# A change to a kernel

A Trainium2 kernel in raw Bass for eight cores. Each change is traced through the code before it is run; then its result is given, and at the end why.

## The inputs

From the reference program:

~~~python
D_MODEL = 4096
BATCH = 1
SEQ = 8192
DEPTH = 1
PLE_DIM = 256
HEAD_DIM = 64
ATTN_WIDTH = D_MODEL // 2
N_Q_HEADS = ATTN_WIDTH // HEAD_DIM
GQA_GROUP = 8
N_KV_HEADS = N_Q_HEADS // GQA_GROUP
KV_WIDTH = N_KV_HEADS * HEAD_DIM
WINDOW = 128
BLOCK = 128
POOL_WINDOWS = (2, 4, 8, 16)
N_POOL_GROUPS = 4
POOL_WIDTH = D_MODEL // 2
POOL_GROUP_DIM = POOL_WIDTH // N_POOL_GROUPS
IN_WIDTH = ATTN_WIDTH + 2 * KV_WIDTH + POOL_WIDTH + 2 * D_MODEL
D_FF = 11008
CONV_WIDTH = 3
RMS_EPS = 1e-6
MASK_VALUE = -1e30
kernel_name = "hybrid_swa_sink_pool_convffn_ple"
def setup_inputs(seed: int = 0) -> dict:
    key = jax.random.key(seed)
    ks = jax.random.split(key, 24)
    f32 = jnp.float32
    def w(k, shape, fan_in):
        return jax.random.normal(k, shape, f32) * (fan_in ** -0.5)
    def gain(k, n):
        return 1.0 + 0.05 * jax.random.normal(k, (DEPTH, n), f32)
    return {
        "x": jax.random.normal(ks[0], (BATCH, SEQ, D_MODEL), f32),
        "p": jax.random.normal(ks[1], (DEPTH, BATCH, SEQ, PLE_DIM), f32),
        "norm_mix_pre": gain(ks[2], D_MODEL),
        "w_in": w(ks[3], (DEPTH, D_MODEL, IN_WIDTH), D_MODEL),
        "attn_sinks": jax.random.normal(ks[4], (DEPTH, N_Q_HEADS), f32),
        "w_pool": w(ks[5], (DEPTH, N_POOL_GROUPS, POOL_GROUP_DIM, POOL_GROUP_DIM), POOL_GROUP_DIM),
        "pool_scale": 1.0 + 0.1 * jax.random.normal(ks[6], (DEPTH, POOL_WIDTH), f32),
        "w_branch_attn": w(ks[7], (DEPTH, ATTN_WIDTH, D_MODEL), ATTN_WIDTH),
        "w_branch_pool": w(ks[8], (DEPTH, POOL_WIDTH, D_MODEL), POOL_WIDTH),
        "w_out": w(ks[9], (DEPTH, D_MODEL, D_MODEL), D_MODEL),
        "norm_mix_post": gain(ks[10], D_MODEL),
        "norm_ffn_pre": gain(ks[11], D_MODEL),
        "w_up": w(ks[12], (DEPTH, D_MODEL, 2 * D_FF), D_MODEL),
        "conv_w": w(ks[13], (DEPTH, CONV_WIDTH, 2 * D_FF), CONV_WIDTH),
        "conv_b": 0.01 * jax.random.normal(ks[14], (DEPTH, 2 * D_FF), f32),
        "w_down": w(ks[15], (DEPTH, D_FF, D_MODEL), D_FF),
        "norm_ffn_post": gain(ks[16], D_MODEL),
        "norm_ple_gate": gain(ks[17], D_MODEL),
        "w_ple_gate": w(ks[18], (DEPTH, D_MODEL, D_MODEL), D_MODEL),
        "w_ple": w(ks[19], (DEPTH, PLE_DIM, D_MODEL), PLE_DIM),
        "norm_ple_post": gain(ks[20], D_MODEL),
    }
~~~

## The kernel

This version passes the check below. Parts that the changes do not touch are left out, as marked.

~~~python
import numpy as np
from contextlib import ExitStack
import concourse.bass as bass
import concourse.mybir as mybir
from concourse.bass_utils import run_bass_kernel_spmd
F32 = mybir.dt.float32
BF16 = mybir.dt.bfloat16
AF = mybir.ActivationFunctionType
ALU = mybir.AluOpType
D = 4096
NCH = 32
DFF = 11008
NFF = 86
TOK = 1024
NE = 1026
NP = 342
HALO = 134
NH = TOK + HALO
# ... lines 19 to 31 left out
NRES = 76
NDIR = 33
XP = 256
XROW = XP + TOK
NSTREAM = NFF - NRES
def kf(ks, f):
    return [(k, f) for k in ks]
K32 = list(range(32))
K16 = list(range(16))
def up_order():
    return list(range(NRES, NFF)) + list(range(NDIR)) + list(range(NDIR, NRES))
def down_order(g):
    fresh = list(range(NDIR, NRES))
    back = [32] + list(range(16, 32)) + list(range(16))
    stream = list(range(NRES, NFF))
    out = []
    if g == 0:
        out += fresh
        for i, k in enumerate(back):
            out.append(k)
            if i % 3 == 1 and stream:
                out.append(stream.pop(0))
    else:
        for i, k in enumerate(fresh + back):
            out.append(k)
            if i % 7 == 4 and stream:
# ... lines 58 to 64 stand in the diff
POS3 = {c: i for i, c in enumerate(P3)}
def plans():
    p = {}
    p["wk"] = kf(K32, 0) + kf(K32, 1)
    p["wu"] = sum((kf(K32, f) for f in range(16)), [])
    p["wq"] = sum((kf(K32, f) for f in range(16)), [])
    p["wga"] = sum((kf(K32, f) for f in range(32)), [])
    p["wgp"] = sum((kf(K32, f) for f in range(32)), [])
    p["wba"] = sum((kf(K16, f) for f in range(32)), [])
    p["wbp"] = sum((kf(K16, f) for f in range(32)), [])
    p["wpool"] = sum((kf(range(4), f) for f in range(16)), [])
    p["wout"] = [(k, f) for k in K32 for f in (0, 1)] + sum((kf(K32, f) for f in range(2, 32)), [])
    uo = up_order()
    p["wup"] = [(k, f) for k in P1 for f in (uo[0], NFF + uo[0])] + \
        sum((kf(K32, i) + kf(K32, NFF + i) for i in uo[1:]), [])
# ... lines 80 to 86 stand in the diff
BLOCKS = {"wdnh": 4, "wpl0": 6, "wpl": 2}
def nblocks(name):
    return BLOCKS.get(name, 8)
def slab_table():
    seq, at, pos = [], {}, {}
    def seg(key, name, n):
        at.setdefault(key, len(seq))
        p0 = pos.get(name, 0)
        pos[name] = p0 + n
        seq.extend((name, p0 + i) for i in range(n))
# ... lines 97 to 114 left out
        seg(("yp", f), "wbp", 2)
    seg(("o", 0), "wout", 8)
    for f in range(2, 32):
# ... lines 118 to 126 stand in the diff
        seg(("pg", f), "wg", 4)
        seg(("pl", f), "wpl", 1)
    at["end"] = len(seq)
    return seq, at
def GATE_ORDER(f):
    return ("ga", "ya", "gp", "yp") if f > 0 else ("ga", "gp", "yp", "ya")
def bank_table():
    out, n, alt = {}, [0, 0], [0]
    def put(key, p=None):
        if p is None:
# ... lines 137 to 139 left out
        out[key] = (p, n[p])
# ... lines 141 to 162 left out
    for j in range(NFF):
# ... lines 164 to 167 left out
SLABS, AT = slab_table()
GRP = bank_table()
def end_of(key):
    n = {"k": 4, "u": 4, "pw": 2, "q": 4, "ga": 4, "gp": 4, "ya": 2, "yp": 2, "pg": 4, "pl": 1, "dn": 22, "up": 8,
         "o": 4}[key[0]]
    if key in (("o", 0), ("o", 1)):
# ... lines 174 to 179 stand in the diff
        return None
    at_ = {2: 0, 4: 1, 7: 2, 10: 3, 12: 4, 15: 5, 18: 6, 20: 7, 23: 8}
    u = at_.get(12 * (f % 2) + t)
    return None if u is None else 9 * (f // 2 - 1) + u
UNITS = 72
def unit(n):
# ... lines 186 to 191 stand in the diff
    xs = list(range(8, 20)) + list(range(21, 27))
    ahead = [("x", i, s, ("pe", o0 + 8 + 5 * i)) for i, s in enumerate(xs)]
    chain = [("r", 10 + i, 28 + i, ("pe", u0)) for i in range(8)]
    free = []
    for i in range(19):
        if 2 <= i < 10:
            free.append((P1[i] % 8, ("x", i)))
        if i < 18:
            free.append((xs[i], ("h", i)))
        else:
            free += [(free[0][0], ("x", i)), (free[1][0], ("h", i))]
    late = [(w, i) for i in range(18, 32) for w in "rx"]
# ... lines 204 to 252 stand in the diff
    for n, (w, j) in enumerate(late):
        assert n < j
        beside.append((w, j, home[n], ("x", n)))
        if w == "r":
            home[j] = home[n]
    return ahead, chain, beside
# ... lines 259 to 264 stand in the diff
        put(("xh", c), c % 9)
    for c in range(30):
        put(("mg", c), c)
# ... lines 268 to 273 left out
    for k in down_order(0):
        if k < NDIR:
            put(("ah", k), k)
    for w, i, s, f in pass2_loads():
# ... lines 278 to 284 left out
def build_nc():
    nc = bass.Bass("TRN2", target_bir_lowering=False, dynamic_dma_scratch_size=4096)
    P = plans()
    uo = up_order()
    do = [down_order(g) for g in range(16)]
    def din(name, shape, dt=F32):
        return nc.dram_tensor(name, list(shape), dt, kind="ExternalInput").ap()
    def dscr(name, shape, dt=F32):
        return nc.dram_tensor(name, list(shape), dt, kind="Internal").ap()
    xT = din("xT", [NCH, 128, XROW])
    xhal_d = din("xhal", [128, 96])
    pT_in = din("pT", [2, 128, TOK])
    wd = {n: din(n, [len(b) // nblocks(n), 128, 128 * nblocks(n)]) for n, b in P.items()}
    wv_d = din("wv", [8, 128, 1024])
    gains_d = din("gains", [128, 6 * NCH])
# ... lines 300 to 309 left out
    R2_d = dscr("r2_scr", [NCH, 128, TOK])
# ... lines 311 to 314 left out
    st = ExitStack()
    with st:
        def sb(name, shape, dt):
            return st.enter_context(nc.sbuf_tensor("sb_" + name, list(shape), dt))
        def sem(name):
            return st.enter_context(nc.semaphore("s_" + name))
# ... lines 321 to 333 left out
        rstd_b = sb("rstd_b", [128, NH], F32)
# ... lines 335 to 337 left out
        ps = st.enter_context(nc.psum_tensor("ps", [128, 8, 512], F32))
        def av(off, n, dt):
            nb = n * (4 if dt == F32 else 2)
            assert off % 4 == 0 and nb % 4 == 0 and off + nb <= ARENA, (off, nb)
            v = arena[:, off // 2:(off + nb) // 2]
            return v.bitcast(F32) if dt == F32 else v
        def avs(off, count, n, dt):
            nb = n * (4 if dt == F32 else 2)
            return [av(off + i * nb, n, dt) for i in range(count)]
# ... lines 347 to 350 left out
        O_AT = SZ_H0
        at = avs(O_AT, 16, NE, BF16)
# ... lines 353 to 360 left out
        Et = avs(O_E, 3, 1024, BF16)
        Ex = av(O_E + 6144, 16, BF16)
        rt = avs(O_E + 6208, 2, 512, F32)
        nt = avs(O_E + 6208 + 4096, 2, 512, F32)
        O_SG = O_E + 6208 + 8192
        SGA = [av(O_T, NE, F32), av(O_V, NE, F32)]
        SGP = [av(O_SG, NE, F32), av(O_V + 4104, NE, F32)]
        MST = avs(O_E, 2, NE, BF16)
        mask = av(O_SG + 4104, 2048, BF16).rearrange("p (a b) -> p a b", a=2)
        atall = arena[:, O_AT // 2:O_AT // 2 + 16 * NE].rearrange("p (c n) -> p c n", c=16)
        xh = avs(O_AT, 9, NH, F32)
        sqh = avs(O_AT + 9 * NH * 4, 2, NH, F32)
        acch = av(O_AT + 11 * NH * 4, NH, F32)
        wvt = avs(O_AT + 55808, 8, 1024, BF16)
        vraw = avs(O_E, 5, 512, F32)
        kraw = av(O_E + 10240, NH, F32)
        ut = av(O_AT, NU, F32)
        su = avs(O_AT + NU * 4, 2, NU, F32)
        mx = avs(O_AT + 3 * NU * 4, 6, NE, BF16)
        merged = avs(0, NCH, NE, BF16)
        O_S = NCH * SZ_E
        slot1 = avs(O_S, 28, NE, F32)
# ... lines 383 to 385 left out
        sq1 = avs(O_S + 27 * SL, 2, TOK, BF16)
        h1p = avs(0, NCH, NE, BF16)
        h1 = [h1p[POS1[c]] for c in range(NCH)]
        h1all = arena[:, 0:NCH * NE].rearrange("p (c n) -> p c n", c=NCH)
        late1 = [av((8 + i) * SL, NE, F32) for i in range(8)]
        O_AH = NRES * 2048
        ah = avs(0, NRES, TOK, BF16)
        ug = avs(O_AH, 2, NE, F32)
        cv = avs(O_AH + 2 * SL, 2, TOK, F32)
        gact = avs(O_AH + 2 * SL + 8192, 2, TOK, BF16)
        aout = avs(O_AH + 2 * SL + 12288, 2, TOK, BF16)
        slot = avs(0, 45, TOK, F32)
        ring = avs(38 * 4096, 6, TOK, BF16)
# ... lines 399 to 408 stand in the diff
        r3slots, _ = pass3_slots()
        r3s = [slot[s] for s in r3slots]
        L1, L2, L3 = pass1_loads(), pass2_loads(), pass3_loads()
        X1 = {i: slot1[s] for part in L1 for w, i, s, f in part if w == "x"}
# ... lines 413 to 419 stand in the diff
        RR3.update({i: slot[s] for part in L3 for w, i, s, f in part if w == "r"})
        s_w = sems("slab_in", N_BF)
        s_wv = sems("wv_in", 4)
# ... lines 423 to 430 left out
        s_rst2 = sems("r2_out", 2)
        s_ao = sems("a_out", 2)
        s_ring = sems("ring_in", 6)
# ... lines 434 to 436 left out
        s_pe = sem("slab_used")
# ... lines 438 to 452 left out
        s_sig = sem("sigmoid_act")
        s_rcopy = sem("r_copy_act")
        s_rsq = sem("r_square_act")
        s_lastsq = sem("last_square_act")
# ... lines 457 to 469 left out
        s_x = sem("x_dve")
# ... lines 471 to 475 left out
        s_acc = sem("acc_dve")
        s_free = sems("set_read", 2)
        s_pair = sems("pair_read", 4)
        def s3(ap):
            return ap.rearrange("p (h n) -> p h n", h=3)
        def s2(ap):
            return ap.rearrange("p (h n) -> p h n", h=2)
        def set_done(e, key):
            p, n = GRP[key]
            e.wait_ge(s_free[p], n)
        def bank3(key):
            return 3 * GRP[key][0]
        def psum3(key, w=NP):
            return ps[:, bank3(key):bank3(key) + 3, 0:w]
        PAIR, npair = {}, [0, 0, 0, 0]
# ... lines 491 to 499 stand in the diff
        for f in range(3):
            put_pair(("p", f), 3)
# ... lines 502 to 504 left out
        def psum2(key):
            q = PAIR[key][0]
            return ps[:, 2 * q:2 * q + 2, :]
# ... lines 508 to 514 stand in the diff
        XST = {(p, i): (i % 10, 16 * (4 * (p - 2) + i // 10 - (i % 10 > 1) * (p - 2) + 1)) for p in (2, 3) for i in range(NCH)}
        LST = {c: (c % 4, 16 * (c // 4 + 1 + (c % 4 < 2))) for c in range(30)}
# ... lines 517 to 521 left out
        for n, i in enumerate(j for j in uo if not NDIR <= j < NRES):
# ... lines 523 to 526 left out
        def up_index(i):
            return uo.index(i)
        def tensor(t):
            def slab(s):
                t.wait_ge(s_w[s % N_BF], 16 * (s // N_BF + 1))
                return wbf[s % N_BF]
            def take(key):
                p, n = GRP[key]
# ... lines 535 to 537 left out
            def take_pair(key):
                q, n = PAIR[key]
                if n > 1:
                    t.wait_ge(s_pair[q], n - 1)
                return 2 * q
            def chunk(s0, ns, b0, npc, pw, rhs, before=None):
                for i in range(ns):
                    w = slab(s0 + i)
                    nb = nblocks(SLABS[s0 + i][0])
                    for q in range(nb):
                        k = 8 * i + q
                        if before is not None:
                            before(k)
                        for h in range(npc):
                            mm = t.matmul(out=ps[:, b0 + h, 0:pw], lhsT=w[:, q * 128:(q + 1) * 128], rhs=rhs(k, h),
                                          start=(k == 0), stop=(k == 8 * ns - 9 + nb))
                    mm.then_inc(s_pe, 1)
                    yield i
            def run(steps):
                for _ in steps:
                    pass
            def scores(n):
                p, tt, s = unit(n)
                j, b0 = p // 2, (3, 5)[n % 2]
# ... lines 562 to 617 left out
            def by_thirds(f, s0):
                for h in range(3):
# ... lines 620 to 622 left out
                    for i in range(4):
# ... lines 624 to 628 left out
                        if h == 2:
                            mm.then_inc(s_pe, 1)
# ... lines 631 to 634 left out
            for i in range(4):
                w = slab(i)
                for q in range(8):
# ... lines 638 to 642 left out
                    if q == 7:
                        mm.then_inc(s_pe, 1)
# ... lines 645 to 668 left out
            def pool_maps(gi, js=range(4)):
                t.wait_ge(s_mx, 4 * gi + 4)
                for j in js:
                    f = 4 * gi + j
                    b0 = take(("pw", f))
# ... lines 674 to 681 left out
                    if j % 2:
                        mm.then_inc(s_pe, 1)
                    else:
                        mm.then_inc(s_pepw, 1)
            for f in range(16):
# ... lines 687 to 690 left out
                b0 = take(("u", f))
# ... lines 692 to 705 left out
            def gate(s, f):
# ... lines 707 to 714 left out
                b0 = take((s, f))
# ... lines 716 to 730 left out
            for i in range(8):
# ... lines 732 to 742 left out
                mm.then_inc(s_pe, 1)
            for f in range(2, 32):
                b0 = take(("o", f))
                run(chunk(AT[("o", f)], 4, b0, 3, NP, lambda k, h: merged[k][:, h * NP:(h + 1) * NP]))
            t.wait_ge(s_acc, 31)
# ... lines 748 to 757 left out
            for i in range(8):
                w = slab(AT[("up", 0)] + i)
                for q in range(8):
# ... lines 761 to 764 left out
                    if n == 0:
                        t.wait_ge(s_x, j + 1)
# ... lines 767 to 769 left out
                    if q == 7:
                        mm.then_inc(s_pe, 1)
# ... lines 772 to 779 left out
                        mm.then_inc(s_pesq, 1)
            for j in range(1, NFF):
# ... lines 782 to 788 stand in the diff
                    t.wait_ge(s_free[1], GRP["total"][1])
                for pos, k in enumerate(do[g]):
                    if pos % 4 == 0:
                        w = slab(down_slab(g, pos))
                    if k >= NRES:
                        si = stream.index((g, k))
                        t.wait_ge(s_ring[si % 6], 16 * (si // 6 + 1))
                        a = ring[si % 6]
                    else:
                        a = ah[k]
                        if g == 0:
                            if k < NDIR:
                                landed(t, ("ah", k))
                            else:
                                t.wait_ge(s_prod, up_index(k) + 1)
                    for j in range(2):
                        if pos == 0:
                            bd[j] = take_pair(("d", 2 * g + j))
                        q = 2 * (pos % 4) + j
                        for h in range(2):
                            mm = t.matmul(out=ps[:, bd[j] + h, :], lhsT=w[:, q * 128:(q + 1) * 128],
# ... lines 810 to 815 stand in the diff
                mm = t.matmul(out=ps[:, h, :], lhsT=ones_f[:], rhs=acce[:, h * 512:(h + 1) * 512], start=True, stop=True)
            mm.then_inc(s_penorm, 1)
            t.wait_ge(s_sqrt, 4)
            for f in range(3):
                take_pair(("g", f))
            for i in range(12):
                w = slab(AT[("pg", 0)] + i)
                for q in range(8):
# ... lines 824 to 831 stand in the diff
                    if q == 7:
# ... lines 833 to 839 stand in the diff
                                          start=(n == 0), stop=(n == 31))
                        mm.then_inc(s_pesq, 1)
# ... lines 842 to 844 left out
            w = slab(AT[("pl", 0)])
            for f in range(3):
                b0 = take_pair(("p", f))
                for k in range(2):
                    q = 2 * f + k
                    for h in range(2):
                        mm = t.matmul(out=ps[:, b0 + h, :], lhsT=w[:, q * 128:(q + 1) * 128],
                                      rhs=pTt[k][:, h * 512:(h + 1) * 512], start=(k == 0), stop=(k == 1))
# ... lines 853 to 859 stand in the diff
            pair_done(t, ("p", 31))
            pair_done(t, ("g", 31))
            pair_done(t, ("p", 30))
            pair_done(t, ("g", 30))
# ... lines 864 to 866 left out
        def scalar(a):
            def sqrt(dst, src):
                return a.activation(out=dst, in_=src, func=AF.Sqrt, bias=epst[:])
            for c in range(NCH):
# ... lines 871 to 873 left out
                a.activation(out=sqh[c % 2] if c else acch, in_=xh[c % 9], func=AF.Square).then_inc(s_sq, 1)
            a.wait_ge(s_pe, 4)
            a.activation(out=s3(kraw), in_=ps[:, 3:6, 0:NHP], func=AF.Copy).then_inc(s_raw, 1)
            a.wait_ge(s_pev, 1)
            for n in (2, 3, 4, 0, 1):
                if n < 4:
                    raw = a.activation(out=vraw[n], in_=ps[:, V_BANK[n], :], func=AF.Copy)
                else:
                    a.activation(out=vraw[4][:, 0:256], in_=ps[:, V_BANK[4], 0:256], func=AF.Copy)
                    raw = a.activation(out=vraw[4][0:2, 256:512], in_=ps[0:2, V_BANK[4], 256:512], func=AF.Copy)
                raw.then_inc(s_raw, 1)
            a.wait_ge(s_hsum, 1)
            sqrt(s3(rstd_b[:, 0:NH]), ps[:, 0:3, 0:NHP]).then_inc(s_sqrt, 1)
# ... lines 887 to 893 left out
            for i in range(10):
# ... lines 895 to 897 left out
                a.activation(out=vt[i][0:m, 0:512].rearrange("p (j n) -> p j n", j=4)[:, :, 64:128],
                             in_=vraw[i // 2][0:m, 256 * (i % 2):256 * (i % 2) + 256].rearrange("p (j n) -> p j n", j=4),
                             func=AF.Copy, scale=rstdT[0:m, i:i + 1]).then_inc(s_v, 1)
            def pool_maps(gi, js=range(4)):
                for j in js:
# ... lines 903 to 905 left out
                    else:
                        a.wait_ge(s_pe, (AT[("pw", 3, j // 2)] if gi == 3 else AT[("pw", gi)] + j // 2) + 1)
# ... lines 908 to 915 left out
            def weights(n):
                p, tt, s = unit(n)
                b0 = (3, 5)[n % 2]
# ... lines 919 to 921 left out
                if tt < 4:
                    a.activation(out=s2(Et[n % 3]), in_=ps[:, b0:b0 + 2, :], func=AF.Exp, scale=0.125).then_inc(s_exp, 1)
                else:
                    a.activation(out=s2(Ex), in_=ps[:, b0:b0 + 2, 0:8], func=AF.Exp, scale=0.125).then_inc(s_exp, 1)
# ... lines 926 to 957 left out
            def gate(s, f):
# ... lines 959 to 964 left out
                if s[0] == "g":
# ... lines 966 to 970 left out
                    a.activation(out=dst, in_=dst, func=AF.Sigmoid).then_inc(s_sig, 1)
# ... lines 972 to 983 left out
            for f in range(32):
                a.wait_ge(s_pe, end_of(("o", f)))
                src = psum3(("o", f))
                if f < 30:
                    if f >= 8:
                        a.wait_ge(s_rst[f % 8], 16 * (f // 8))
                    a.activation(out=s3(rs1[f % 8]), in_=src, func=AF.Copy).then_inc(s_rcopy, 1)
                    halo1(f)
                if f >= 2:
                    a.wait_ge(s_acc, f - 1)
                sq = a.activation(out=s3(sqc if f else accs), in_=src, func=AF.Square)
                if f < 30:
                    sq.then_inc(s_free[GRP[("o", f)][0]], 1)
                    a.wait_ge(s_rcopy, f + 1)
                    a.dma_start(out=R1_d[f], in_=rs1[f % 8][:, 2:NE]).then_inc(s_rst[f % 8], 16)
                else:
                    sq.then_inc(s_lastsq, 1)
                    halo1(f).then_inc(s_rcopy, 1)
            a.wait_ge(s_penorm, 1)
            sqrt(s2(rpost[:, 2:NE]), ps[:, 6:8, :])
            sqrt(rpost[:, 0:2], ps[:, bank3(("o", 30)), 400:402]).then_inc(s_sqrt, 1)
            for i in range(NCH):
                c = P1[i]
                a.wait_ge(s_x, i + 1)
                a.activation(out=h1p[i][:, 2:NE], in_=X1[i][:, 2:NE], func=AF.Copy,
# ... lines 1009 to 1011 left out
                a.activation(out=sq1[i % 2], in_=X1[i][:, 2:NE], func=AF.Square).then_inc(s_h, 1)
# ... lines 1013 to 1015 left out
            sqrt(s2(rstd_b[:, 2:NE]), ps[:, 6:8, :])
            sqrt(rstd_b[:, 0:2], ps[:, bank3(("up", 0, 0)), 400:402]).then_inc(s_sqrt, 1)
            nst = [0]
            def store_a(j):
                i = uo[j]
                if not NDIR <= i < NRES:
# ... lines 1022 to 1033 left out
            for j in range(NFF):
                gelu(j)
                if j:
                    store_a(j - 1)
                if 3 <= j < 33:
                    store_x1(j - 3)
# ... lines 1040 to 1062 stand in the diff
                b, n = XST[(p, i)]
                if n > 16:
                    a.wait_ge(s_xst[b], n - 16)
                a.dma_start(out=dst, in_=src).then_inc(s_xst[b], 16)
            for i in range(NCH):
                c = P2[i]
                a.wait_ge(s_x, 32 + i + 1)
                a.activation(out=h2p[i], in_=X2[i], func=AF.Copy, scale=gains[:, 4, c:c + 1]).then_inc(s_h, 1)
                if i >= 2:
                    a.wait_ge(s_pesq, 32 + i - 1)
                a.activation(out=sq2[i % 2], in_=X2[i], func=AF.Square).then_inc(s_h, 1)
                store_x(2, i, x2_d[c], X2[i])
            a.wait_ge(s_pesq, 64)
# ... lines 1076 to 1082 stand in the diff
                    a.wait_ge(s_acc, 62 + f - 1)
                a.activation(out=sqf if f else accf, in_=r3s[f % 8], func=AF.Square).then_inc(s_rsq, 1)
                if f < 24:
                    a.dma_start(out=R3_d[f], in_=r3s[f % 8]).then_inc(s_rst[f % 8], 16)
# ... lines 1087 to 1094 left out
            sqrt(s2(rstd_b[:, 0:TOK]), ps[:, 0:2, :]).then_inc(s_sqrt, 1)
            for i in range(NCH):
                a.wait_ge(s_x, 64 + i + 1)
# ... lines 1098 to 1100 left out
        def vector(v):
# ... lines 1102 to 1106 left out
            def accumulate(acc, sq, n):
                v.tensor_tensor(out=acc, in0=acc, in1=sq, op=ALU.add).then_inc(s_acc, 1)
                v.wait_ge(s_acc, n)
            def recip(w):
                return v.reciprocal(out=rstd_b[:, 0:w], in_=rstd_b[:, 0:w])
# ... lines 1112 to 1115 left out
            for c in range(NCH):
# ... lines 1117 to 1137 left out
            v.wait_ge(s_pe, 8)
# ... lines 1139 to 1141 left out
            for f in range(16):
                gi = f // 4
                v.wait_ge(s_pe, end_of(("u", f)))
# ... lines 1145 to 1156 left out
                if f >= 6:
                    v.wait_ge(s_pe, AT[("pw", (f - 6) // 4)] + 2)
# ... lines 1159 to 1189 left out
            def third(f, h, last, dst):
                if h < 2:
                    v.wait_ge(s_third, 2 * f + h + 1)
                else:
                    v.wait_ge(s_pe, last)
                v.tensor_tensor(out=dst[:, h * NP:(h + 1) * NP], in0=ps[:, (3 * f + h) % 2, 0:NP],
                                in1=rstd_b[:, EO + h * NP:EO + (h + 1) * NP], op=ALU.mult).then_inc(s_qf, 1)
# ... lines 1197 to 1204 left out
            def gate(s, f):
# ... lines 1206 to 1220 left out
                v.wait_ge(s_pe, end_of((s, f)))
# ... lines 1222 to 1226 left out
                v.wait_ge(s_sig, sig_n[("ga" if s == "ya" else "gp", f)])
# ... lines 1228 to 1243 left out
            for f in range(1, 32):
# ... lines 1245 to 1248 left out
                else:
                    v.wait_ge(s_lastsq, f - 29)
# ... lines 1251 to 1258 left out
            for i in range(NCH):
                c = P1[i]
                landed(v, ("x1", i))
                if i < 2:
                    residual(c, s3(X1[i]), psum3(("o", c)), 1, s3(rpost)).then_inc(s_x, 1)
# ... lines 1264 to 1268 left out
                residual(c, X1[i][:, 2:NE], RR1[i][:, 2:NE], 1, rpost[:, 2:NE]).then_inc(s_x, 1)
# ... lines 1270 to 1272 left out
            def conv(j, val):
# ... lines 1274 to 1276 left out
                v.wait_ge(s_pe, end_of(("up", j)) - (0 if val or j == 0 else 4))
# ... lines 1278 to 1280 left out
                v.tensor_tensor(out=s3(u), in0=psum3(("up", j, val)), in1=s3(rstd_b[:, 0:NE]),
# ... lines 1282 to 1287 left out
                link(v.scalar_tensor_tensor(out=d, in0=u[:, 1:1 + TOK], scalar=convp[:, f, 1:2], in1=d, op0=ALU.mult,
                                            op1=ALU.add))
                v.scalar_tensor_tensor(out=d, in0=u[:, 0:TOK], scalar=convp[:, f, 0:1], in1=d, op0=ALU.mult,
                                       op1=ALU.add).then_inc(s_conv_done, 1)
                if val:
                    v.wait_ge(s_conv_done, 2 * j + 2)
                    v.wait_ge(s_gelu, j + 1)
                    if NDIR <= i < NRES:
                        dst = ah[i]
# ... lines 1297 to 1303 left out
            out_no = {i: n for n, i in enumerate(x for x in uo if not NDIR <= x < NRES)}
# ... lines 1305 to 1309 left out
            for j in range(NFF):
# ... lines 1311 to 1314 left out
                    conv(j, val)
                if 2 <= j < 32:
                    again(j - 2)
# ... lines 1318 to 1335 stand in the diff
                    landed(v, ("r2", i))
                residual(c, X2[i], RR2[i], 3, rstd_b[:, 0:TOK]).then_inc(s_x, 1)
            v.wait_ge(s_sqrt, 5)
            recip(TOK).then_inc(s_rstd, 1)
# ... lines 1340 to 1348 stand in the diff
                    v.wait_ge(s_pepl, f + 1)
                else:
                    v.wait_ge(s_pe, AT[("pl", max(f, 3))] + 1 if f >= 3 else AT[("pl", 0)] + 1)
                v.wait_ge(s_sig, 64 + f + 1)
                if f >= 8:
                    b, n = R3ST[f - 8]
                    v.wait_ge(s_rst[b], n)
                else:
# ... lines 1357 to 1373 stand in the diff
                ple_square(f - 1)
            ple_square(31)
            v.wait_ge(s_sqrt, 6)
            recip(TOK).then_inc(s_rstd, 1)
            v.wait_ge(s_rstd, 6)
            for i in range(NCH):
# ... lines 1380 to 1382 left out
                residual(P3[i], X3[i], RR3[i], 5, rstd_b[:, 0:TOK]).then_inc(s_x, 1)
        def gpsimd(g):
            def fetch(s):
                name, idx = SLABS[s]
                if s >= N_BF:
                    g.wait_ge(s_pe, s - N_BF + 1)
# ... lines 1389 to 1397 left out
            for s in range(8, AT[("up", 0)] + N_BF):
# ... lines 1399 to 1409 left out
            g.wait_ge(s_rcopy, 32)
# ... lines 1411 to 1420 left out
            g.wait_ge(s_x, 18)
            g.tensor_tensor(out=h1all[:, 16:32, 0:2], in0=xc2[:, 16:32, :],
                            in1=gpos[:, 16:32].unsqueeze(2).broadcast_to([128, 16, 2]), op=ALU.mult).then_inc(s_halo, 1)
# ... lines 1424 to 1429 stand in the diff
                fetch(s)
        def sync(y):
            def load_x(c):
# ... lines 1433 to 1437 left out
            for c in range(NCH):
# ... lines 1439 to 1455 left out
            for c in range(30):
                if c == 0:
                    y.wait_ge(s_pe, AT[("ya", 30)])
                y.wait_ge(s_mst[c % 2], 16 * (c // 2 + 1))
                y.dma_start(out=merged[c], in_=mg_d[c]).then_inc(s_in[LAND[("mg", c)][0]], 16)
            def put(key, dst, src):
                y.dma_start(out=dst, in_=src).then_inc(s_in[LAND[key][0]], 16)
            for part in L1:
                for w, i, s, (kind, n) in part:
                    if kind == "pe":
                        y.wait_ge(s_pe, n)
                    elif kind == "x":
                        y.wait_ge(s_x, n + 1)
# ... lines 1469 to 1472 left out
                    if w == "r":
                        if part is not L1[1]:
                            assert 18 <= i
                        y.wait_ge(s_rst[P1[i] % 8], 16 * (P1[i] // 8 + 1))
                        put(("r1", i), RR1[i][:, 2:NE], R1_d[P1[i]])
                    elif i < 2:
# ... lines 1479 to 1482 left out
            for c in range(30):
# ... lines 1484 to 1486 left out
                    y.wait_ge(s_lx, c - 3)
                put(("lx", c), slot1[c % 4][:, 2:NE], xT[c][:, XP:XROW])
# ... lines 1489 to 1494 stand in the diff
                    return
                g, k = stream[n]
                ringpos[0] += 1
# ... lines 1498 to 1505 stand in the diff
            for k in do[0]:
                if k >= NRES:
                    load_stream()
                elif k < NDIR:
                    stored_a(y, k)
                    put(("ah", k), ah[k], a_d[k])
            for n in range(ringpos[0], len(stream) - 10):
                load_stream()
            def load2(w, i, s, f):
                kind, n = f
                if kind == "pe":
                    y.wait_ge(s_pe, n)
                elif kind == "x":
                    y.wait_ge(s_x, 32 + n + 1)
# ... lines 1520 to 1522 left out
                c = P2[i]
                if w == "r":
                    y.wait_ge(s_rst2[c % 2], 16 * (c // 2 + 1))
                    put(("r2", i), RR2[i], R2_d[c])
                else:
                    b, m = LST[c] if c < 30 else (c - 30, 16)
                    y.wait_ge(s_lst[b], m)
# ... lines 1530 to 1538 stand in the diff
                load_stream()
            for load in L2[n2:]:
                load2(*load)
            ahead, chain, beside = L3
            y.wait_ge(s_h, 128)
            for w, i, s, (kind, n) in ahead:
                if kind == "x":
                    x_stored(y, 2, n)
                else:
                    y.wait_ge(s_x, 32 + n + 1)
# ... lines 1549 to 1558 stand in the diff
                    y.wait_ge(s_rst[b], m)
                    put(("r3", i), RR3[i], R3_d[c])
                else:
                    x_stored(y, 2, POS2[c])
# ... lines 1563 to 1565 left out
        block = st.enter_context(nc.Block())
# ... lines 1567 to 1572 left out
def _pack(w, seq, nb=8):
    kk, n = w.shape
    wb = w.reshape(kk // 128, 128, n // 128, 128)
    ks = np.array([k for k, _ in seq])
    fs = np.array([f for _, f in seq])
    out = np.empty((len(seq) // nb, 128, nb, 128), np.float32)
    for s in range(len(seq) // nb):
        out[s] = wb[ks[s * nb:s * nb + nb], :, fs[s * nb:s * nb + nb], :].transpose(1, 0, 2)
    return out.reshape(len(seq) // nb, 128, nb * 128)
# ... lines 1582 to 1594 left out
def make_in_maps(inp, cores=range(N_CORES)):
    f = lambda a: np.ascontiguousarray(np.asarray(a, dtype=np.float32))
    P = plans()
# ... lines 1598 to 1612 left out
    shared = dict(
# ... lines 1614 to 1619 left out
        wdnh=_pack(f(inp["w_down"])[0], P["wdnh"], 4), wg=_pack(f(inp["w_ple_gate"])[0], P["wg"]),
# ... lines 1621 to 1625 left out
    for c in cores:
# ... lines 1627 to 1633 left out
        pos = np.arange(c * TOK - 2, c * TOK + 16)
# ... lines 1635 to 1648 left out
~~~

## The check

Each version is built for the chip and then run in the instruction-level simulator with its race detector on. The run must end, and the outputs must be finite and agree with the reference within bounds. A version can fail by a data race, a semaphore race, a deadlock, NaN or inf, wrong values, a read of memory that it has not written, or a refusal by the build. The simulator fills memory that was never written with NaN and refuses most reads of bytes that still belong to an earlier tile.

## Change 1, to the kernel above

~~~diff
--- before.py
+++ after.py
@@ -58,7 +58,7 @@
                 out.append(stream.pop(0))
     return out + stream
 P1 = [30, 31] + list(range(22, 30)) + list(range(22))
-P2 = [30, 31, 28, 29] + list(range(28))
+P2 = list(range(28, 32)) + list(range(28))
 P3 = list(range(24, 32)) + list(range(24))
 POS1 = {c: i for i, c in enumerate(P1)}
 POS2 = {c: i for i, c in enumerate(P2)}
@@ -80,7 +80,7 @@
     dn = [[(k, 2 * g + j) for k in down_order(g) for j in (0, 1)] for g in range(16)]
     p["wdn"] = sum((b[:168] for b in dn), [])
     p["wdnh"] = sum((b[168:] for b in dn), [])
-    p["wg"] = [(k, f) for k in P2 for f in (0, 1, 2)] + sum((kf(K32, f) for f in range(3, 32)), [])
+    p["wg"] = [(k, f) for k in P2 for f in (0, 1, 2)] + sum((kf(P2, f) for f in range(3, 32)), [])
     p["wpl0"] = [(k, f) for f in range(3) for k in (0, 1)]
     p["wpl"] = [(k, f) for f in range(3, 32) for k in (0, 1)]
     return p
@@ -118,9 +118,13 @@
         seg(("o", f), "wout", 4)
     for j in range(NFF):
         seg(("up", j), "wup", 8)
-    for g in range(16):
+    for g in range(14):
         seg(("dn", g), "wdn", 21)
         seg(("dnh", g), "wdnh", 1)
+    at[("dn", 14)] = at[("dn", 15)] = len(seq)
+    for i in range(21):
+        seq.extend([("wdn", 14 * 21 + i), ("wdn", 15 * 21 + i)])
+    seq.extend([("wdnh", 14), ("wdnh", 15)])
     seg(("pg", 0), "wg", 12)
     seg(("pl", 0), "wpl0", 1)
     for f in range(3, 32):
@@ -174,6 +178,8 @@
         return AT[("o", 0)] + 8
     if key == ("pg", 0):
         return AT[key] + 12
+    if key[0] == "dn" and key[1] >= 14:
+        return AT[key] + 44
     return AT[key] + n
 def third_unit(f, t):
     if f < 2:
@@ -186,6 +192,8 @@
     u = n % 9
     return n // 9, u // 2, (u % 2 if u < 8 else None)
 def down_slab(g, pos):
+    if g >= 14:
+        return AT[("dn", g)] + 2 * (pos // 4) + g - 14
     return AT[("dn", g)] + pos // 4
 def pass1_loads():
     o0, u0 = AT[("o", 0)], AT[("up", 0)]
@@ -204,49 +212,48 @@
     beside = [(w, i, s, f) for (w, i), (s, f) in zip(late, free)]
     return ahead, chain, beside
 def pass2_loads():
-    g15 = down_order(15)
-    end = AT[("pg", 0)]
+    order = down_order(15)
     def dies(s):
-        return ("pe", down_slab(15, max(g15.index(2 * s), g15.index(2 * s + 1))) + 1)
-    dying = [(s, dies(s)) for s in list(range(17, 38)) + [16]]
-    want = [("x", i) for i in range(4)] + [(w, i) for i in range(4, 13) for w in "xr"]
-    out = [(w, i, s, f) for (w, i), (s, f) in zip(want, dying)]
-    out.append(("r", 13, 8, dies(8)))
-    out.append(("x", 13, 38, ("pe", end)))
+        return down_slab(15, max(order.index(2 * s), order.index(2 * s + 1))) + 1
+    dying = sorted(range(38), key=dies)
+    want = [("x", i) for i in range(4)] + [(w, i) for i in range(4, 21) for w in "rx"]
+    out = [(w, i, s, ("pe", dies(s))) for (w, i), s in zip(want, dying)]
     home = {(w, i): s for w, i, s, f in out}
-    free = sorted([(i + 4, home[("x", i)], ("st", i)) for i in range(14)] + [(i, home[("r", i)], ("x", i)) for i in range(4, 13)])
-    n = 0
-    for i in range(14, 32):
+    free = [(i + 4, home[("x", i)], ("st", i)) for i in range(21)] + \
+        [(i, home[("r", i)], ("x", i)) for i in range(5, 21, 2)]
+    for i in range(21, 32):
         for w in "rx":
-            if w == "r" and i <= 20:
-                out.append((w, i, i - 5, dies(i - 5)))
-                continue
+            free.sort()
             key, s, f = free.pop(0)
             assert key < i, (key, i)
             out.append((w, i, s, f))
-            free = sorted(free + [(i + (4 if w == "x" else 0), s, ("st" if w == "x" else "x", i))])
+            if w == "x":
+                free.append((i + 4, s, ("st", i)))
+            elif i % 2:
+                free.append((i, s, ("x", i)))
     return out
+def h2_homes():
+    r = {i: s for w, i, s, f in pass2_loads() if w == "r"}
+    return [43, 44] + [r[2 * m] for m in range(2, 16)]
 def last_tenants():
-    return {s: (w, i) for w, i, s, f in pass2_loads()}
+    return {s: (w, i) for w, i, s, f in pass2_loads() if s not in h2_homes()}
 def pass3_slots():
     t = last_tenants()
-    order = sorted(range(16, 39), key=lambda s: t[s][1] + (4 if t[s][0] == "x" else 0))
+    order = sorted(t, key=lambda s: t[s][1] + (4 if t[s][0] == "x" else 0))
     return order[:8], order[8:]
 def pass3_loads():
     rs, xs = pass3_slots()
     t = last_tenants()
     ahead = [("x", i, s, t[s]) for i, s in enumerate(xs)]
     nx = len(ahead)
-    dead = list(range(16))
-    chain = [("r", i, dead.pop(0), None) for i in range(8, nx)]
+    dead = [(s, ("pe", AT[("pg", 31)] + (2 * m + 1) // 8 + 1)) for m, s in enumerate(h2_homes())]
+    chain = [("r", i) + dead.pop(0) for i in range(8, nx)]
     i = nx
     while len(dead) >= 2:
-        chain += [("r", i, dead.pop(0), None), ("x", i, dead.pop(0), None)]
+        chain += [("r", i) + dead.pop(0), ("x", i) + dead.pop(0)]
         i += 1
     late = [(w, j) for j in range(i, 32) for w in "rx"]
-    if dead:
-        chain.append((late[0][0], late[0][1], dead.pop(0), None))
-        late = late[1:]
+    assert not dead
     home = {j: s for w, j, s, f in chain if w == "r"}
     home.update({j: rs[P3[j] % 8] for j in range(8)})
     beside = []
@@ -259,6 +266,7 @@
 def landings():
     n, out = {}, {}
     def put(key, b):
+        b = b if b < 40 else b - 5
         n[b] = n.get(b, 0) + 1
         out[key] = (b, 16 * n[b])
     for c in range(NCH):
@@ -399,10 +407,10 @@
         sqe = slot[41]
         acce = slot[42]
         r2s = slot[43:45]
-        h2p = avs(0, NCH, TOK, BF16)
-        h2 = [h2p[POS2[c]] for c in range(NCH)]
+        h2p = [av(4096 * h2_homes()[i // 2] + 2048 * (i % 2), TOK, BF16) for i in range(NCH)]
         sq2 = avs(41 * 4096, 2, TOK, BF16)
-        SG = [slot[43], slot[44], slot[39]]
+        SG = [slot[38], slot[39]]
+        sqlast = [slot[41], slot[38], slot[39], slot[40]]
         sqf = slot[41]
         accf = slot[42]
         pTt = avs(40 * 4096, 2, TOK, BF16)
@@ -413,7 +421,7 @@
         RR1 = {i: rs1[P1[i] % 8] for i in range(2, 10)}
         RR1.update({i: (late1[s - 28] if s >= 28 else slot1[s]) for part in L1 for w, i, s, f in part if w == "r"})
         X2 = {i: slot[s] for w, i, s, f in L2 if w == "x"}
-        RR2 = {2: r2s[0], 3: r2s[1]}
+        RR2 = {0: r2s[0]}
         RR2.update({i: slot[s] for w, i, s, f in L2 if w == "r"})
         X3 = {i: slot[s] for part in L3 for w, i, s, f in part if w == "x"}
         RR3 = {i: r3s[P3[i] % 8] for i in range(8)}
@@ -491,9 +499,9 @@
         def put_pair(key, q):
             npair[q] += 1
             PAIR[key] = (q, npair[q])
-        for f in range(30):
+        for f in range(29):
             put_pair(("d", f), f % 4)
-        for f in (30, 31):
+        for f in (29, 30, 31):
             PAIR[("d", f)] = (f % 4, npair[f % 4] + 1)
         for f in range(3):
             put_pair(("g", f), f)
@@ -508,7 +516,7 @@
         def pair_done(e, key):
             q, n = PAIR[key]
             e.wait_ge(s_pair[q], n)
-        stream = [(g, k) for g in range(16) for k in do[g] if k >= NRES]
+        stream = [(g, k) for g in range(15) for k in do[g] if k >= NRES]
         def landed(e, key):
             b, n = LAND[key]
             e.wait_ge(s_in[b], n)
@@ -782,7 +790,7 @@
                 for v in range(2):
                     b0 = take(("up", j, v))
                     run(chunk(AT[("up", j)] + 4 * v, 4, b0, 3, NP, lambda k, h: h1[k][:, h * NP:(h + 1) * NP]))
-            for g in range(16):
+            for g in range(14):
                 bd = [0, 0]
                 if g == 0:
                     t.wait_ge(s_free[0], GRP["total"][0])
@@ -810,6 +818,26 @@
                                           rhs=a[:, h * 512:(h + 1) * 512], start=(pos == 0), stop=(pos == NFF - 1))
                     if pos % 4 == 3 or pos == NFF - 1:
                         mm.then_inc(s_pe, 1)
+            bd = [None] * 4
+            for i in range(22):
+                for gg in (14, 15):
+                    w = slab(down_slab(gg, 4 * i))
+                    for q, k in enumerate(do[14][4 * i:4 * i + 4]):
+                        pos = 4 * i + q
+                        if k >= NRES:
+                            si = stream.index((14, k))
+                            t.wait_ge(s_ring[si % 6], 16 * (si // 6 + 1))
+                            a = ring[si % 6]
+                        else:
+                            a = ah[k]
+                        for j in range(2):
+                            f = 2 * gg + j
+                            if pos == 0:
+                                bd[f - 28] = take_pair(("d", f))
+                            for h in range(2):
+                                mm = t.matmul(out=ps[:, bd[f - 28] + h, :], lhsT=w[:, (2 * q + j) * 128:(2 * q + j + 1) * 128],
+                                              rhs=a[:, h * 512:(h + 1) * 512], start=(pos == 0), stop=(pos == NFF - 1))
+                    mm.then_inc(s_pe, 1)
             t.wait_ge(s_acc, 62)
             pair_done(t, ("d", 28))
             for h in range(2):
@@ -824,8 +852,8 @@
                     n, f = (8 * i + q) // 3, (8 * i + q) % 3
                     if f == 0:
                         t.wait_ge(s_h, 64 + 2 * n + 1)
-                    if n == 0 and f == 2:
-                        t.wait_ge(s_x, 33)
+                    if n == 0 and f > 0:
+                        t.wait_ge(s_x, 33 + f)
                     for h in range(2):
                         mm = t.matmul(out=ps[:, 2 * f + h, :], lhsT=w[:, q * 128:(q + 1) * 128],
                                       rhs=h2p[n][:, h * 512:(h + 1) * 512], start=(n == 0), stop=(n == 31))
@@ -833,7 +861,7 @@
                         mm.then_inc(s_pe, 1)
                     if f == 2:
                         if n == 0:
-                            t.wait_ge(s_x, 34)
+                            t.wait_ge(s_x, 36)
                         t.wait_ge(s_h, 64 + 2 * n + 2)
                         for h in range(2):
                             mm = t.matmul(out=ps[:, 6 + h, :], lhsT=ones_b[:], rhs=sq2[n % 2][:, h * 512:(h + 1) * 512],
@@ -853,7 +881,7 @@
                 mm.then_inc(s_pe if f == 2 else s_pepl, 1)
             for f in range(3, 32):
                 b0 = take_pair(("g", f))
-                run(chunk(AT[("pg", f)], 4, b0, 2, 512, lambda k, h: h2[k][:, h * 512:(h + 1) * 512]))
+                run(chunk(AT[("pg", f)], 4, b0, 2, 512, lambda k, h: h2p[k][:, h * 512:(h + 1) * 512]))
                 b0 = take_pair(("p", f))
                 run(chunk(AT[("pl", f)], 1, b0, 2, 512, lambda k, h: pTt[k][:, h * 512:(h + 1) * 512]))
             t.wait_ge(s_acc, 93)
@@ -1040,23 +1068,23 @@
             store_a(NFF - 1)
             for q in range(2):
                 a.wait_ge(s_ao[q], 16 * ((NFF - NRES + NDIR + 1 - q) // 2))
-            for f in range(32):
+            for f in range(28):
                 a.wait_ge(s_pe, end_of(("dn", f // 2)))
                 src = psum2(("d", f))
-                if f < 30:
-                    if f >= 2:
-                        a.wait_ge(s_rst2[f % 2], 16 * (f // 2))
-                    a.activation(out=s2(r2s[f % 2]), in_=src, func=AF.Copy).then_inc(s_rcopy, 1)
+                if f >= 2:
+                    a.wait_ge(s_rst2[f % 2], 16 * (f // 2))
+                a.activation(out=s2(r2s[f % 2]), in_=src, func=AF.Copy).then_inc(s_rcopy, 1)
                 if f >= 2:
                     a.wait_ge(s_acc, 31 + f - 1)
-                sq = a.activation(out=s2(sqe if f else acce), in_=src, func=AF.Square)
-                if f < 30:
-                    sq.then_inc(s_pair[PAIR[("d", f)][0]], 1)
-                else:
-                    sq.then_inc(s_lastsq, 1)
-                if f < 28:
-                    a.wait_ge(s_rcopy, 32 + f + 1)
-                    a.dma_start(out=R2_d[f], in_=r2s[f % 2]).then_inc(s_rst2[f % 2], 16)
+                a.activation(out=s2(sqe if f else acce), in_=src, func=AF.Square).then_inc(s_pair[PAIR[("d", f)][0]], 1)
+                a.wait_ge(s_rcopy, 32 + f + 1)
+                a.dma_start(out=R2_d[f], in_=r2s[f % 2]).then_inc(s_rst2[f % 2], 16)
+            a.wait_ge(s_pe, end_of(("dn", 14)))
+            a.wait_ge(s_acc, 31 + 27)
+            for f in range(28, 32):
+                a.activation(out=s2(sqlast[f - 28]), in_=psum2(("d", f)), func=AF.Square).then_inc(s_lastsq, 1)
+            a.wait_ge(s_rst2[0], 16 * 14)
+            a.activation(out=s2(r2s[0]), in_=psum2(("d", 28)), func=AF.Copy).then_inc(s_pair[PAIR[("d", 28)][0]], 1)
             a.wait_ge(s_penorm, 2)
             sqrt(s2(rstd_b[:, 0:TOK]), ps[:, 0:2, :]).then_inc(s_sqrt, 1)
             def store_x(p, i, dst, src):
@@ -1076,7 +1104,7 @@
             sqrt(s2(rstd_b[:, 0:TOK]), ps[:, 6:8, :]).then_inc(s_sqrt, 1)
             def sigmoid(f):
                 pair_done(a, ("g", f))
-                a.activation(out=SG[f % 3], in_=SG[f % 3], func=AF.Sigmoid).then_inc(s_sig, 1)
+                a.activation(out=SG[f % 2], in_=SG[f % 2], func=AF.Sigmoid).then_inc(s_sig, 1)
             def square3(f):
                 pair_done(a, ("p", f))
                 if f >= 2:
@@ -1318,18 +1346,18 @@
             for f in range(1, 32):
                 if f == 1:
                     pair_done(v, ("d", 0))
-                if f < 30:
+                if f < 28:
                     pair_done(v, ("d", f))
                 else:
-                    v.wait_ge(s_lastsq, f - 27)
-                accumulate(acce, sqe, 31 + f)
+                    v.wait_ge(s_lastsq, f - 25)
+                accumulate(acce, sqe if f < 28 else sqlast[f - 28], 31 + f)
             v.wait_ge(s_sqrt, 4)
             recip(TOK).then_inc(s_rstd, 1)
             v.wait_ge(s_rstd, 4)
             for i in range(NCH):
                 c = P2[i]
                 landed(v, ("x2", i))
-                if i < 2:
+                if 1 <= i < 4:
                     residual(c, s2(X2[i]), psum2(("d", c)), 3, s2(rstd_b[:, 0:TOK])).then_inc(s_x, 1)
                     continue
                 if i >= 4:
@@ -1340,9 +1368,9 @@
             v.wait_ge(s_rstd, 5)
             def ple_gate(f):
                 v.wait_ge(s_pe, end_of(("pg", f)) if f >= 3 else AT[("pg", 0)] + 12)
-                if f >= 3:
-                    pair_done(v, ("p", f - 3))
-                v.tensor_tensor(out=s2(SG[f % 3]), in0=psum2(("g", f)), in1=s2(rstd_b[:, 0:TOK]),
+                if f >= 2:
+                    pair_done(v, ("p", f - 2))
+                v.tensor_tensor(out=s2(SG[f % 2]), in0=psum2(("g", f)), in1=s2(rstd_b[:, 0:TOK]),
                                 op=ALU.mult).then_inc(s_pair[PAIR[("g", f)][0]], 1)
             def ple_prod(f):
                 if f < 2:
@@ -1357,17 +1385,18 @@
                     w, i = last_tenants()[r3slots[f]]
                     if w == "x":
                         x_stored(v, 2, i)
-                v.tensor_tensor(out=s2(r3s[f % 8]), in0=s2(SG[f % 3]), in1=psum2(("p", f)),
+                v.tensor_tensor(out=s2(r3s[f % 8]), in0=s2(SG[f % 2]), in1=psum2(("p", f)),
                                 op=ALU.mult).then_inc(s_pair[PAIR[("p", f)][0]], 1)
-            for f in range(3):
-                ple_gate(f)
             def ple_square(f):
                 v.wait_ge(s_rsq, f + 1)
                 accumulate(accf, sqf, 62 + f)
-            for f in range(3):
-                ple_prod(f)
-                if f == 2:
-                    ple_square(1)
+            ple_gate(0)
+            ple_gate(1)
+            ple_prod(0)
+            ple_gate(2)
+            ple_prod(1)
+            ple_prod(2)
+            ple_square(1)
             for f in range(3, 32):
                 ple_gate(f)
                 ple_prod(f)
@@ -1424,6 +1453,7 @@
             for s in range(AT[("up", 0)] + N_BF, AT[("pg", 0)] + 4):
                 fetch(s)
             g.wait_ge(s_pe, AT[("pg", 0)])
+            g.wait_ge(s_acc, 62)
             for q in range(2):
                 g.dma_start(out=pTt[q], in_=pT_in[q]).then_inc(s_p[q], 16)
             for s in range(AT[("pg", 0)] + 4, len(SLABS)):
@@ -1489,6 +1519,9 @@
                 y.wait_ge(s_rst[c % 8], 16 * (c // 8 + 1))
                 put(("lr", c), slot1[4 + c % 4][:, 2:NE], R1_d[c])
             ringpos = [0]
+            def streamed(n):
+                g, k = stream[n]
+                return down_slab(15 if g == 14 else g, do[g].index(k)) + 1
             def load_stream():
                 n = ringpos[0]
                 if n >= len(stream):
@@ -1498,8 +1531,7 @@
                 if g == 0:
                     stored_a(y, k)
                 if n >= 6:
-                    g0, k0 = stream[n - 6]
-                    y.wait_ge(s_pe, down_slab(g0, do[g0].index(k0)) + 1)
+                    y.wait_ge(s_pe, streamed(n - 6))
                 y.dma_start(out=ring[n % 6], in_=a_d[k]).then_inc(s_ring[n % 6], 16)
             y.wait_ge(s_pe, AT[("dn", 0)])
             y.wait_ge(s_prod, NFF)
@@ -1530,9 +1562,7 @@
                     put(("x2", i), X2[i], x1_d[c])
             n2 = 0
             for n in range(len(stream) - 10, len(stream)):
-                g, k = stream[n]
-                g0, k0 = stream[n - 6]
-                freed = down_slab(g0, do[g0].index(k0)) + 1
+                freed = streamed(n - 6)
                 while n2 < len(L2) and L2[n2][3][0] == "pe" and L2[n2][3][1] < freed:
                     load2(*L2[n2])
                     n2 += 1
@@ -1549,10 +1579,11 @@
                 y.wait_ge(s_pe, AT[("pg", 3 + i)])
                 x_stored(y, 2, POS2[P3[i]])
                 put(("x3", i), X3[i], x2_d[P3[i]])
-            y.wait_ge(s_pe, len(SLABS))
-            for w, i, s, f in chain + beside:
-                if f is not None:
-                    y.wait_ge(s_x, 64 + f[1] + 1)
+            for w, i, s, (kind, n) in chain + beside:
+                if kind == "pe":
+                    y.wait_ge(s_pe, n)
+                else:
+                    y.wait_ge(s_x, 64 + n + 1)
                 c = P3[i]
                 if w == "r":
                     b, m = R3ST[c]
~~~

### Trace

1. The hunks, in order.
- `P2` becomes 28, 29, 30, 31, 0..27, and `wg` is packed in `P2` order for every f.
- `slab_table`, `end_of` and `down_slab` interleave down groups 14 and 15.
- `pass2_loads`, `h2_homes` and the pass 3 tables give new homes in arena slots 0..37, 43 and 44.
- `landings` maps b>=40 to b-5.
- `h2p` moves into slots 43, 44 and 14 homes of RR2; `SG` becomes slots 38, 39; `sqlast` is 41, 38, 39, 40.
- `RR2` has only 0 in `r2s`; the `PAIR` entries for d29..31 are uncounted; `stream` covers 15 groups.
- TensorE runs groups 14 and 15 together on all four bank pairs, and the gate waits on `s_x` change.
- ScalarE's drain loop ends at f=27; the four last groups are squared from PSUM and d28 alone is copied.
- VectorE reads `sqlast` and takes PSUM residuals for i=1..3; the PLE order is changed for two SG buffers.
- GpSimd waits `s_acc` 62 before loading pT; sync takes ring release points from `streamed` and waits per chain entry.

2. Slab order. For g=14, pos 0 gives AT+0 and g=15 gives AT+1. A middle trip, pos 40, gives AT+20 and AT+21. The last, pos 84, gives AT+42 and AT+43, which are `("wdnh", 14), ("wdnh", 15)`. The tensor loop runs 22 trips of two slabs with one `mm.then_inc(s_pe, 1)` each, 44 in all, matching `AT[key] + 44`. The last trip has two k and four 128-column blocks, which is the width of `wdnh`. Closed.

3. PSUM pairs. d28 is (0, 8); d29, d30 and d31 are (1, 8), (2, 8), (3, 8). `take_pair` waits for 7 in each, and f=0..27 release each pair seven times. The norm matmul uses banks 0 and 1 after `pair_done(t, ("d", 28))`, which needs the eighth release, made by ScalarE's copy of d28. g1 (pair 1) waits `s_x` 34, so residual i=1 of d29 has ended. g2 waits 35 for d30, and the norm in banks 6, 7 waits 36 for d31. Those PSUM reuses close. VectorE's reads follow `s_sqrt` 4, which ScalarE issues after its squares, and `s_lastsq` runs 3 to 6 for f=28..31, matching `f - 25` after the two of pass 1.

4. Ring and squares. The ring is 6 x 2048 = 12288 bytes, slots 38, 39, 40. `sqlast` overwrites them after `end_of(("dn", 14))`, when every ring read has ended. Slot 41 is also `sqe`; `a.wait_ge(s_acc, 31 + 27)` orders its last reader. pT in slot 40 waits for `s_acc` 62, the accumulate of `sqlast[3]`. Closed. For the group 14 entries `streamed` names the group 15 slab, the later reader of each ring entry. Closed.

5. Pass 2 homes. There are 38 dying slots for 4 + 34 loads. The refill list starts with 21 x entries and 8 odd r entries, with keys 4, 5, 5, 6, 7, 7 and so on. At i=21 the keys 4 and 5 are popped, and at i=31 the popped keys are about 17 and 18, so `assert key < i` holds. An even r slot is never handed out again, so the 14 RR2 homes of `h2p` are held exclusively. `h2p[2m]` is written after `s_x` shows residual 2m done, which was the last reader of RR2[2m]. Closed.

6. Slots 43 and 44 are `r2s[0]` and `r2s[1]`. Who last uses them before `h2p` writes? ScalarE's f=26 copies into `r2s[0]` and f=27 into `r2s[1]`; each then starts `a.dma_start(out=R2_d[f], in_=r2s[f % 2]).then_inc(s_rst2[f % 2], 16)`. Each parity has 14 stores, so the last ones bring both semaphores to 224.
For slot 43, `a.wait_ge(s_rst2[0], 16 * 14)` stands before the copy of d28. The later `h2p[0]` write follows VectorE's read through `s_x` 33. Closed for slot 43.

7. Is there such a wait for slot 44? The old loop had one: at f=29 `a.wait_ge(s_rst2[f % 2], 16 * (f // 2))` is `s_rst2[1] >= 224`. The new loop ends at f=27, where the wait is 16 * 13 = 208, covering the store of f=25 only. The added lines wait on `s_rst2[0]` alone. At i=2 ScalarE runs `a.wait_ge(s_x, 32 + i + 1)`, that is 35, then writes `h2p[2]`, the first 2048 bytes of slot 44 per partition. i=3 writes the second 2048. The store of f=27 reads all 4096.

8. Could another engine carry that order to ScalarE? `s_x` 35 comes from VectorE's residual i=2, which needs `landed(v, ("x2", 2))`, PSUM d30 and `s_sqrt` 4. The x2 load waits `s_pe` and `s_lst`, not `s_rst2`. The printed sync wait is `y.wait_ge(s_rst2[c % 2], 16 * (c // 2 + 1))` on an r2 load; it reaches 224 for parity 1 only at c=27, which is i=31 under the new `P2`. That load sits at the end of L2 on a slot freed by a store or residual of i near 13 to 17. ScalarE issues the stores that feed such releases in program order after `h2p[2]`. So that wait comes too late.
The f=26 completion does not cover f=27: it is an earlier DMA, and the Trainium skill's DMA page says completion is not FIFO per issuing engine. The `dma_start` stands ahead of the activation on ScalarE's queue, but that orders only issue. The read of slot 44 by the DMA and the write by the activation are therefore unordered. In time, two whole down groups lie between, so the bytes would likely be right; the ordering is still missing.

9. Pass 3. There are 24 tenants outside `h2_homes`: 8 go to r3s and 16 to xs. Chain uses 16 dead homes: r8..r15, then four r/x pairs i=16..19, so `assert not dead` holds. Each home waits on the `pg` 31 slab containing k=2m+1, and `chunk` now reads `h2p[k]` in the packed order of `wg`. Closed. Slots 43 and 44 map to landing semaphores 38 and 39; the size of `s_in` is left out, so that bound cannot be checked.

10. PLE with two SG buffers. `ple_gate(2)` waits p0's release, which `ple_prod(0)` makes just before it on VectorE. `ple_prod(0)` needs g0's sigmoid and p0's matmul, neither of which depends on g2's SG buffer once PE has finished g0..g2. No cycle appears in the printed lines.

11. Weighing. Slab counts, PSUM release and pass 3 homes close. The one fault found is slot 44: the store of `r2s[1]` for f=27 is not waited for before `h2p[2]` overwrites it, since the shortened loop dropped the f=29 wait. It is missing on every schedule, so the race detector is forecast to report a data race, with values otherwise likely right.

Verdict before the run: it fails with a data race (chance of passing: 10 in 100).

### Result

The version failed with a data race.

~~~text
RaceCondition: Single-core race (core 0)
WRITE(sb_arena) without proper synchronization with prior op READ(sb_arena) that updates s_r2_out1 to 224, but this WRITE only waited on s_r2_out1 >= 208. The prior op is SDMA packets on HWDGE queue of Activation (qActDynamicHW) engines 0,1,2,3,4,5,6,7,8,9,10,11,12,13,14,15 (#162 on engine 0).
Prior Instruction I-46004 : ACT DMACopy out=[dt.float32@r2_scr_set+3538944:[[1024, 128], [1, 1024]]] in=[dt.float32@sb_arena_set+45056:[[46080, 128], [1, 1024]]] queue=qActDynamicHW mode=Copy oob_is_err=True cce_op=AluOpType.bypass single_packet=False ant_dge_precooked=True  update:S[s_r2_out1]+=16
Current Instruction I-46024 : ACT Activation out=[dt.bfloat16@sb_arena_set+90112:[[92160, 128], [1, 1024]]] in=[dt.float32@sb_arena_set+19456:[[46080, 128], [1, 1024]], 0, dt.float32@sb_gains_set+158:[[192, 128], [1, 1]], 0] func=ActivationFunctionType.Copy  update:S[s_h_act]++1
~~~

## Trying a fix

Step 7 found it: "s_r2_out1 >= 208" is the loop's last wait for `s_rst2[1]`, and 224 is the f=27 store. The write at bf16 element 90112 is byte 180224, slot 44, `h2p[2]`. ScalarE must wait for 224 first. Slot 43 already has such a wait.

~~~diff
--- before.py
+++ after.py
@@ -1085,4 +1085,5 @@
                 a.activation(out=s2(sqlast[f - 28]), in_=psum2(("d", f)), func=AF.Square).then_inc(s_lastsq, 1)
             a.wait_ge(s_rst2[0], 16 * 14)
+            a.wait_ge(s_rst2[1], 16 * 14)
             a.activation(out=s2(r2s[0]), in_=psum2(("d", 28)), func=AF.Copy).then_inc(s_pair[PAIR[("d", 28)][0]], 1)
             a.wait_ge(s_penorm, 2)
~~~

Odd f from 1 to 27 give 14 stores, so 224 is reached; all were issued earlier on ScalarE, and the new wait cannot deadlock. It precedes both `h2p[2]` and `h2p[3]` in program order, which covers all 4096 bytes of slot 44. No memory or semaphore is added. The remaining risk is a later fault in the new pass 2 and pass 3 homes or the two SG buffers, hidden until now; the printed lines show none. Chance of passing: 85 in 100.

The patched version passed the check.

The run confirms the cause: with both parities waited to 224 the check passes, though the patched version was not run on a chip. The patch cures the fault. The wait is needed only before `h2p[2]`. Standing ahead of the d28 copy, it also puts that copy, the square root and the writes of `h2p[0]` and `h2p[1]` after the f=27 store, which none of them requires. The printed code shows no other place to mend.

## Why change 1 failed

The deciding rule is the one the message applies: issuing a DMA on an engine does not order its read before that engine's later write, while waiting for its full semaphore count does. Before the change the loop ran on to f=29, whose wait asked for 224, and slot 44 did not hold `h2p`.

On a chip the order is equally absent, but all of groups 14 and 15 runs between, so actual damage is unlikely and not run.

The trace in hindsight. The forecast was right. Step 7 decided it, and step 8 closed the other routes. The two-group gap in step 8 is a timing estimate that no run shows. Step 8 also passes over a few left-out lines of `load2`, and step 9 leaves the size of `s_in` open. The patched version, with only the added wait, settles that size for this check, and bears out the pass 3 homes and the two-buffer `SG` order. The trace named no second fault, and the run showed none.

To carry over. When a staging loop is shortened and its buffers get new tenants, check for each buffer that the final store's full semaphore count is waited for before the first new write, since the dropped iterations may have carried that wait.
